# A change to a kernel

A Trainium2 kernel in raw Bass. Each change is traced through the code before it is run; then its result is given, and at the end why.

## The inputs

From the reference program:

~~~python
D_MODEL = 2048
BATCH = 1
SEQ = 256
DEPTH = 1
N_MIXERS = 4
GROUP_WIDTH = D_MODEL // N_MIXERS
N_HEADS_GLA = 4
N_HEADS_GDN = 4
N_POOL_GROUPS = 4
N_HEADS_FOX = 4
HEAD_DIM = GROUP_WIDTH // 4
GLA_KEY_DIM = HEAD_DIM // 2
GLA_GATE_RANK = 16
GLA_GATE_TAU = 16.0
GDN_CONV = 4
POOL_WINDOWS = (2, 4, 8, 16)
POOL_GROUP_DIM = GROUP_WIDTH // N_POOL_GROUPS
CHUNK = 64
FOX_BLOCK = 128
D_FF = 256 * int(math.ceil(8 * D_MODEL / 3 / 256))
FFN_CONV = 3
EPS = 1e-6
IN_SPLITS = (
    N_HEADS_GLA * GLA_KEY_DIM,
    N_HEADS_GLA * GLA_KEY_DIM,
    GROUP_WIDTH,
    GROUP_WIDTH,
    GLA_GATE_RANK,
    3 * GROUP_WIDTH,
    GROUP_WIDTH,
    N_HEADS_GDN,
    N_HEADS_GDN,
    GROUP_WIDTH,
    GROUP_WIDTH,
    GROUP_WIDTH,
    GROUP_WIDTH,
    N_HEADS_FOX,
)
IN_WIDTH = sum(IN_SPLITS)
SPLIT_IDX = tuple(sum(IN_SPLITS[:i + 1]) for i in range(len(IN_SPLITS) - 1))
HEAD_DIM_2 = 64
NSA_HEADS = 16
NSA_KV_HEADS = 2
NSA_HPG = NSA_HEADS // NSA_KV_HEADS
NEG = -1e30
def setup_inputs(seed=0):
    out = dict(first_inputs(seed))
    for name, value in second_inputs(seed + 1).items():
        if name != "x":
            out[name + "_2"] = value
    return out
def setup_inputs(seed=0):
    import zlib
    import numpy as np
    out = dict(_drawn_inputs(seed))
    spreads = {}
    factors = {'gla_w_lr': 3.4,
     'gla_b_lr': 8.0,
     'gla_norm': 4.491,
     'gdn_a_log': 6.163,
     'gdn_norm': 5.134,
     'pool_scale': 3.726,
     'fox_f_bias': 116.848,
     'ffn_conv_b': 8.0,
     'attn_norm_2': 7.218,
     'cmp_pos_k_2': 8.0,
     'sinks_2': 38.136,
     'ffn_norm_2': 41.7,
     'final_norm_2': 22.082,
     'cmp_pos_v_2': 8.0}
    for name, (base, spread) in spreads.items():
        noise = np.random.default_rng([zlib.crc32(name.encode()), seed]).standard_normal(out[name].shape)
        drawn = base * np.exp(spread * noise) if base else spread * noise
        out[name] = jnp.asarray(drawn.astype(out[name].dtype))
    for name, factor in factors.items():
        out[name] = (out[name] * factor).astype(out[name].dtype)
    return out
~~~

## The kernel

This version passes the check below. Parts that the changes do not touch are left out, as marked.

~~~python
from contextlib import ExitStack
import concourse.bass as bass
import numpy as np
from concourse import mybir
ALU = mybir.AluOpType
ACT = mybir.ActivationFunctionType
F32 = mybir.dt.float32
I32 = mybir.dt.int32
U32 = mybir.dt.uint32
X_AXIS = mybir.AxisListType.X
P = 128
T = 256
NT = T // P
D = 2048
KT = D // P
NB = 512
SLOTS = 4
KS = KT // SLOTS
HD = 128
DK = 64
CH = 64
SUB = 16
# ... lines 23 to 30 left out
QA, KC, VC, KSL, VSL, KW, VW, GATE, QB, KB, VB, W2 = 0, 1024, 1152, 1280, 1408, 1536, 1664, 1792, 1840, 2864, 2992, 3120
NCMP = 15
WINS = (2, 4, 8, 16)
BLK = {}
_b = 0
for _n, _c in (("in1", 12), ("out1", 4), ("up", 22), ("down", 11), ("in2", 7), ("out2", 4), ("wq", 4)):
    BLK[_n] = _b
    _b += _c
EVB = {"in1": 0, "out1": 12, "in2": 16, "out2": 23}
# ... lines 40 to 50 left out
def tables():
# ... lines 52 to 54 left out
    cols = {}
# ... lines 56 to 65 left out
    row, col = i[:, None] % CH, np.arange(CH)[None, :]
# ... lines 67 to 91 left out
    at, off = {}, 0
    for name, c in cols.items():
        at[name] = (off, c.shape[1])
        off += c.shape[1]
    return at, np.concatenate([np.asarray(c, np.float32) for c in cols.values()], axis=1)
# ... lines 97 to 114 left out
class Chain:
    def __init__(self, eng, at, own):
        self.eng, self.at, self.own, self.n, self.turn = eng, at, own, {}, None
    def __call__(self, ins, name=None, wait=True):
# ... lines 119 to 124 left out
    def begin(self, i, **per):
        self.per, self.turn, self.before = per, i, dict(self.n)
# ... lines 127 to 132 left out
def build(nc, a, out, scratch, shifted):
    ctx = ExitStack()
    sb = lambda n, s, d=F32: ctx.enter_context(nc.sbuf_tensor(n, s, d))
    sems = {}
    def sem(name):
        name = STEP_OF[name][0] if name in STEP_OF else name
        if name not in sems:
            sems[name] = ctx.enter_context(nc.semaphore(name))
        return sems[name]
    def at(name, n):
        return sem(name), n + STEP_OF[name][1] if name in STEP_OF else n
    tab = sb("tab", [P, TAB.shape[1]])
    tb = lambda name, w=None: tab[:, TAB_AT[name][0]:TAB_AT[name][0] + (w or TAB_AT[name][1])]
    ident = tb("ident")
# ... lines 147 to 153 left out
    hT = sb("hT", [P, KT, T])
    yT = sb("yT", [P, KT, T])
    xs = yT[:].rearrange("p k t -> p (k t)").rearrange("p (t d) -> p t d", t=NT)
    gates = sb("gates", [P, 2, D])
    proj = sb("proj", [P, NT, W1])
    c_col = sb("c_col", [P, KT])
    mod_col = sb("mod_col", [P, 64])
    stat = sb("stat", [P, 32])
    arena = sb("arena", [P, 12800])
    ps = ctx.enter_context(nc.psum_tensor("ps", [P, 8, NB], F32))
    flat_proj = proj[:].rearrange("p t n -> p (t n)")
    def carve(base, sizes):
        views, off = {}, 0
        for name, shape in sizes.items():
            n = int(np.prod(shape))
            v = base[:, off:off + n]
            if len(shape) == 2:
                v = v.rearrange("p (a b) -> p a b", b=shape[1])
            elif len(shape) == 3:
                v = v.rearrange("p (a b c) -> p a b c", b=shape[1], c=shape[2])
            views[name] = v
            off += n
        assert off <= base.shape[1], (off, base.shape)
        return views
# ... lines 178 to 182 left out
    w1v = {n: a[n].rearrange("(k p) n -> p k n", p=P) for n in ("w_in", "w_out", "ffn_w_gate", "ffn_w_up", "w_in_2", "w_out_2", "peer_wq_2")}
# ... lines 184 to 201 left out
    TURNS = [(FOX_Q, P, 2, "act"), (FOX_Q + 256, P, 2, "act"), (FOX_K, P, 2, "vec"), (FOX_K + 256, P, 2, "vec"),
# ... lines 203 to 212 left out
    part_y = arena[:, 11776:12800].rearrange("p (t n) -> p t n", t=NT)
    gdn |= carve(flat_proj, {"rows": (8, P), "erows": (8, P), "dT": (8, P), "LT": (8, P), "off": (8, P), "inv": (8, P), "invT": (8, P),
                             "X": (8, P), "attnT": (8, P), "wT": (8, P), "kb": (4, T)})
    gdn |= carve(hT[:].rearrange("p k t -> p (k t)"), {"k_end": (2, 8, P), "k_w": (8, P), "v_b": (8, P)})
    ffn = carve(arena[:], {"y": (1, NB), "y2": (2, NB), "gate": (4, T), "act": (2, 4, T)})
    p2 = flat_proj[:, 0:NT * W2].rearrange("p (t n) -> p t n", t=NT)
    DOWN = FF // P // SLOTS
    BRANCHES = ("slc", "win", "cmp", "ban")
    UNITS = [(t, br) for t in range(NT) for br in BRANCHES]
# ... lines 222 to 229 stand in the diff
        "w2": (2, P), "gate": (6, 16), "least": (NU, 2), "sum": (NU, 2), "sink": (NU, 2), "esink": (NU, 2)})
    kv_twice = yT[:].rearrange("p k t -> p (k t)")[:, 0:20 * P].rearrange("p (s m) -> p s m", m=P)
    TWICE = (KC, VC, KSL, KW, KB)
    rel = sb("rel", [32, 32])
    bias_rows = arena[0:32, 4 * 3 * MB:4 * 3 * MB + 384]
# ... lines 235 to 239 left out
    peer = carve(arena[:], {"q": (2, 2, T), "score": (HEADS, 2, P), "sum": (1, TOP * TOP), "hot": (TOP, TOP), "val": (2, TOP), "at_f": (2, TOP),
# ... lines 241 to 263 left out
    def _(sp):
        def load(name, dst, src):
            sp.dma_start(dst, src).then_inc(sem(name), 16)
# ... lines 267 to 270 left out
        def slot_load(view, u, s, first, cols, w, turn=0):
            if not first:
                sp.wait_ge(*at("unit_used", turn + (u + s - SLOTS + 1)))
            sp.dma_start(ring[:, s, :, 0:w], view[:, KS * s:KS * (s + 1), cols]).then_inc(sem(f"slot{s}"), 16)
        for name, (tile, r0, n) in VEC.items():
            src = {"norm_mix": "norm_mix", "norm_ffn": "norm_ffn", "attn_norm": "attn_norm_2", "ffn_norm2": "ffn_norm_2",
# ... lines 277 to 281 left out
        for j, (src, n) in enumerate((("fox_f_bias", 4), ("gdn_dt_bias", 4), ("gdn_a_log", 4), ("sinks_2", 16))):
            load("small_in", small[:, 4 * j:4 * j + n], a[src].partition_broadcast(P))
        def stream(view, blk, n, tail, col0=0):
            with sp.Fori(0, n) as i:
                for s in range(SLOTS):
                    slot_load(view, blk * SLOTS, s, False, bass.ds(i * NB + col0, NB), NB, i * SLOTS)
            if tail:
                for s in range(SLOTS):
                    slot_load(view, (blk + n) * SLOTS, s, False, slice(n * NB + col0, n * NB + col0 + tail), tail)
        def first_load(q, b):
            if q:
                sp.wait_ge(*at("unit_used", SLOTS * (q - 1) + b + 1))
# ... lines 294 to 302 stand in the diff
        sp.wait_ge(*at("gates_zero", 1))
        for g in range(2):
            load("gate_bias_in", gates[0:1, g, :], a["b_mod"].rearrange("(g n) -> g n", n=D)[2 + 3 * g:3 + 3 * g, :])
        sp.wait_ge(*at("bias_rows", 1))
        sp.dma_start(scratch, bias_rows).then_inc(sem("bias_saved"), 16)
# ... lines 308 to 310 left out
        stream(w1v["w_in"], BLK["in1"] + SLOTS, 7, W1 - SLOTS * FIRST - 7 * NB, SLOTS * FIRST)
        sp.wait_ge(*at("unit_used", SLOTS * BLK["out1"]))
        load("mixer_w_in", w_lr, a["gla_w_lr"])
        load("mixer_w_in", pool["pw"], a["pool_w"].rearrange("g c d -> c g d"))
        def out1_load(u):
            b, part = OUT1[u]
            if u >= SLOTS:
                sp.wait_ge(*at("unit_used", SLOTS * BLK["out1"] + u - SLOTS + 1))
            sp.dma_start(ring[:, u % SLOTS, :, :], w1v["w_out"][:, KS * part:KS * (part + 1), NB * b:NB * (b + 1)]).then_inc(sem(f"slot{u % SLOTS}"), 16)
# ... lines 320 to 322 left out
        for half in range(2):
# ... lines 324 to 337 left out
        with sp.Fori(0, DOWN) as i:
            for s in range(SLOTS):
                sp.wait_ge(*at("unit_used", i * SLOTS + (BLK["down"] * SLOTS + s - SLOTS + 1)))
# ... lines 341 to 355 left out
        sp.wait_ge(*at("unit_used", SLOTS * (BLK["wq"] + 4)))
        load("norm_in", out_gain, a["final_norm_2"].partition_broadcast(P))
        for t in range(NT):
            for half in range(2):
                cols = slice(D // 2 * half, D // 2 * (half + 1))
                sp.wait_ge(*at("out_row", 2 * t + half + 1))
# ... lines 362 to 364 left out
    def _(pool_eng):
        def mod_load(cols, j):
            pool_eng.dma_start(mod["ring"][:, j % 4], w_mod[:, 2 * j:2 * j + 2, cols]).then_inc(sem(f"mod_slot{j % 4}"), 16)
        for j in range(4):
            mod_load(slice(0, MB), j)
        pool_eng.memset(gates[:], 0.0).then_inc(sem("gates_zero"), 1)
        for j in range(4, MOD_UNITS):
            pool_eng.wait_ge(*at("mod_used", j - 3))
            mod_load(slice(0, MB), j)
        with pool_eng.Fori(1, 10) as i:
            for j in range(MOD_UNITS):
                pool_eng.wait_ge(*at("mod_used", i * MOD_UNITS + (j - 3)))
                pool_eng.sem_inc(sem("pool_turn"), 1)
                mod_load(bass.ds(i * MB, MB), j)
        plink = Chain(pool_eng, at, "pool_chain")
        pool_eng.wait_ge(*at("unit_used", SLOTS * BLK["out1"]))
# ... lines 381 to 386 left out
        pool_eng.wait_ge(g0, n0)
# ... lines 388 to 392 left out
        for g, win in enumerate(WINS):
            src = (pw, pw2)[g % 2]
# ... lines 395 to 397 left out
        pool_eng.wait_ge(*at("fox_out", 4))
        pool_eng.memset(proj[:, :, POOL_U:POOL_U + 1536], 0.0).then_inc(sem("far_zero"), 1)
        pool_eng.wait_ge(*at("mix_out", 4))
        for n in range(2):
            for j in range(MOD_UNITS):
                if n or j >= 4:
                    pool_eng.wait_ge(*at("mod_used", MOD_EARLY + n * MOD_UNITS + j - 3))
                pool_eng.dma_start(mod["late"][:, j % 4], w_mod[:, 2 * j:2 * j + 2, (10 + n) * MB:(11 + n) * MB]).then_inc(sem(f"mod_slot{j % 4}"), 16)
        def q_in(i, past):
            for k, col in enumerate((QA, QB)):
                ins = pool_eng.tensor_copy(hyb["q_in"][:, k], p2[:, :, bass.ds(i * P + (col + P * past), P)])
            ins.then_inc(sem("q_in"), 1)
        def scaled(i, past, u):
            t, br = UNITS[u]
            n = {"cmp": (7, 15)[t]}.get(br, P * (t + 1))
            pool_eng.wait_ge(*at("att_fac", at_unit(i, past, u + 1)))
            p = hyb["p"][:, u % 4, :, 0:n]
            pool_eng.tensor_tensor(p, p, hst["sum"][:, u, :].unsqueeze(2).to_broadcast([P, 2, n]), ALU.mult).then_inc(sem("att_p"), 1)
        def head_pair(i, past, more=True):
            for u in range(NU):
                scaled(i, past, u)
# ... lines 419 to 425 stand in the diff
            head_pair(i, 1)
        head_pair(0, 7, False)
        def gather(table, g, r, n):
            pool_eng.wait_ge(*at(f"free{n % ROWS}", n // ROWS + 1))
            pool_eng.indirect_dma_start(row_slots[n % ROWS], None, table, bass.IndirectOffsetOnAxis(expert[:, 0, TOP * g + r:TOP * g + r + 1], 0))\
                    .then_inc(sem(f"row{n % ROWS}"), 16)
        pool_eng.wait_ge(*at("experts", 1))
        for r in range(TOP):
            gather(a["peer_u_2"], 0, r, U_ROW(0, r))
        for g in range(GS):
            if g + 1 < GS:
                pool_eng.wait_ge(*at("experts", g + 2))
# ... lines 438 to 442 left out
    def _(act):
        link = Chain(act, at, "act_chain")
# ... lines 445 to 447 left out
        def norm(n, scaled=True):
            for t in range(NT):
                act.activation(xs[:, t], x[:, t], ACT.Square, accum_out=stat[:, t:t + 1]).then_inc(sem("squares"), 1)
            act.wait_ge(*at("mean_sq", n + 1))
            act.activation(stat[:, 4:6], stat[:, 2:4], ACT.Sqrt).then_inc(sem("root"), 1)
# ... lines 453 to 456 left out
            act.activation(xs[:, 1], x[:, 1], ACT.Copy, scale=stat[:, 7:8]).then_inc(sem("xs_act"), 1)
        def norm_cols(n, scale, shift):
            for g in range(0, 8, 2):
                act.wait_ge(*at("hT_turned", n * 8 + g + 1))
                for k in range(2):
                    f = 2 * g + k
                    ins = act.activation(hT[:, f, :], ps[:, g % 4, T * k:T * (k + 1)], ACT.Identity, scale=scale[:, f:f + 1],
                                         bias=shift[:, f:f + 1] if shift is not None else 0.0)
# ... lines 465 to 471 left out
        def evac(blk, n, dst, tail, tiles=1, col0=0, scale=None):
            def one(turn, cols, b, w):
                act.wait_ge(*at("unit_used", turn + SLOTS * (blk + b + 1)))
                pair = 2 * (b % 2)
                if scale is None:
                    ins = act.copy(dst[:, 0:tiles, cols], ps[:, pair:pair + tiles, 0:w])
                else:
                    ins = act.activation(dst[:, 0, cols], ps[:, pair, 0:w], ACT.Copy, scale=scale)
                ins.then_inc(sem("evac_act"), 1)
            with act.Fori(0, n // 2) as i:
                for b in range(2):
                    one(i * (2 * SLOTS), bass.ds(i * (2 * NB) + b * NB + col0, NB), b, NB)
            if n % 2:
                one(0, slice((n - 1) * NB + col0, n * NB + col0), n - 1, NB)
            if tail:
                one(0, slice(n * NB + col0, n * NB + col0 + tail), n, tail)
# ... lines 488 to 493 left out
        for g in range(8):
            act.wait_ge(*at("hT_turned", g + 1))
            act.copy(hT[:, 2 * g:2 * g + 2, :], ps[:, g % 4, :].rearrange("p (k t) -> p k t", k=2)).then_inc(sem("hT_raw"), 1)
# ... lines 497 to 501 left out
        for b in range(SLOTS):
            act.wait_ge(*at("unit_used", SLOTS * (SLOTS - 1) + b + 1))
            act.copy(proj[:, :, FIRST * b:FIRST * (b + 1)], ps[:, 2 * b:2 * b + 2, 0:FIRST]).then_inc(sem("evac_act"), 1)
# ... lines 505 to 524 left out
        for h in range(4):
            act.wait_ge(*at("fox_pT", h + 1))
            act.copy(fox["pT"][:, h, :], ps[:, 5 + h % 2, 0:384]).then_inc(sem("fox_pT_out"), 1)
# ... lines 528 to 551 left out
        def head_norm(m, sq):
# ... lines 553 to 557 left out
            act.activation(sq, sq, ACT.Exp, scale=-0.5).then_inc(sem("o_root"), 1)
# ... lines 559 to 580 left out
        act.activation(gdn["sq"], gdn["sq"], ACT.Exp, scale=-0.5).then_inc(sem("qk_root"), 1)
# ... lines 582 to 593 left out
        for n in range(8):
            src = ps[:, n // 4, P * (n % 4):P * (n % 4 + 1)]
# ... lines 596 to 611 left out
        def residual_evac(blk, ev, turned=None):
            for i in range(4):
                act.wait_ge(*at("unit_used", SLOTS * blk + (OUT1_LAST[i][2] if ev == EVB["out1"] else SLOTS * (i + 1))))
                if i or ev > 12:
                    act.wait_ge(*at("added", ev // 23 * 4 + i))
                act.copy(ffn["y"][:, 0, :], ps[:, 2 * (i % 2), :]).then_inc(sem("evac_act"), 1)
# ... lines 618 to 625 left out
        def conv_group(i):
            act.wait_ge(*at("unit_used", i * 8 + SLOTS * (BLK["up"] + 1)))
            act.wait_ge(*at("up_free", i + 1))
            for f in range(4):
                act.activation(ffn["gate"][:, f, :], ps[:, f, 0:T], ACT.Identity, scale=vcols[:, 2, bass.ds(i * 4 + f, 1)],
                               bias=vcols[:, 2, bass.ds(i * 4 + (44 + f), 1)]).then_inc(sem("conv_tap2"), 1)
# ... lines 632 to 642 left out
        with act.Fori(2, DOWN - 1, 2) as i:
            for par in range(2):
                act.wait_ge(*at("unit_used", i * SLOTS + SLOTS * (BLK["down"] - 1 + par)))
                act.copy(ffn["act"][:, par], act_store[:, bass.ds(i * 4 + 4 * par, 4), :]).then_inc(sem("staged"), 1)
        act.wait_ge(*at("unit_used", SLOTS * (BLK["down"] + DOWN - 2)))
        act.copy(ffn["act"][:, 0], act_store[:, 4 * (DOWN - 1):4 * DOWN, :]).then_inc(sem("staged"), 1)
        for g in range(4):
            raw_cols(2, g, 2 * g, vc("attn_norm", 0, 16))
        act.wait_ge(*at("x_done", 5))
        norm(2, scaled=False)
# ... lines 653 to 667 stand in the diff
            act.wait_ge(*at("att_max", at_unit(i, past, u + 1)))
            if br == "ban":
                act.activation(hst["esink"][:, u % NU, :], hst["sink"][:, u % NU, :], ACT.Exp)
            for h in range(2):
                ins = act.activation(hyb["p"][:, u % 4, h, 0:n], ps[:, u % 4, T * h:T * h + n], ACT.Exp, bias=hst["least"][:, u % NU, h:h + 1], scale=-1.0,
                                     accum_out=hst["sum"][:, u % NU, h:h + 1])
            ins.then_inc(sem("att_exp"), 1)
        def q_out(k):
            for h in range(2):
                r = slice(DK * h, DK * (h + 1))
                ins = act.activation(hyb["q"][r, k, h, :], ps[r, 4 + k, T:2 * T], ACT.Copy, scale=DK ** -0.5)
            ins.then_inc(sem("q_out"), 1)
        def turned_out(i, past, u, more):
# ... lines 681 to 684 left out
            if past or u >= 2:
                act.wait_ge(*at("att_pv", at_unit(i, past, u)))
            r, n = {"cmp": ((7, 15)[t], 2)}.get(br, (P, 2 * (t + 1)))
            act.copy(hyb["pT"][0:r, u % 2, 0:n, :], ps[0:r, 4 + u % 2, 0:P * n].rearrange("p (a b) -> p a b", b=P)).then_inc(sem("att_pT"), 1)
        act.wait_ge(*at("q_zero", 1))
# ... lines 690 to 695 stand in the diff
            act.wait_ge(*at("att_pv", at_unit(i, past, u + 2)))
            act.copy(yT[:, bass.ds(i + (past + 8 * k), 1), :], ps[:, 6 + k, 0:T].unsqueeze(1)).then_inc(sem("att_out"), 1)
        def head_pair(i, past, more=True):
            for u in range(NU):
                if u + 2 < NU or more:
# ... lines 701 to 720 left out
        def last_norm(t):
            for half in range(2):
                cols = slice(D // 2 * half, D // 2 * (half + 1))
                act.wait_ge(*at("x_done", 8 + 2 * t + half))
                act.activation(xs[:, t, cols], x[:, t, cols], ACT.Square, accum_out=stat[:, 2 * half + t:2 * half + t + 1]).then_inc(sem("squares"), 1)
            act.wait_ge(*at("mean_sq", 6 + t))
            act.activation(stat[:, 4 + t:5 + t], stat[:, 2 + t:3 + t], ACT.Sqrt, scale=1.0 / D, bias=stat[:, 30:31]).then_inc(sem("root"), 1)
        def take_head(h):
            if h % 2:
                act.wait_ge(*at("unit_used", SLOTS * (BLK["wq"] + h // 2 + 1)))
# ... lines 731 to 738 left out
            act.activation(peer["score"][:, h], scored[:, 0], ACT.Copy, scale=stat[:, 6:7]).then_inc(sem("score_out"), 1)
            act.activation(later[:, 2 * h:2 * h + 2, :], scored[:, 1], ACT.Copy, scale=stat[:, 7:8]).then_inc(sem("later_out"), 1)
# ... lines 741 to 746 left out
        for g in range(GS):
            act.wait_ge(*at("h_done", g + 1))
            h = peer["h"][:, 0, TOP * g:TOP * (g + 1)]
            act.activation(h, h, ACT.Gelu_apprx_tanh).then_inc(sem("h_gelu"), 1)
# ... lines 751 to 753 left out
            for j, r in enumerate(by_pe(g)):
                act.activation(diag[:, j, :], ident, ACT.Copy, scale=peer["weight"][:, 0, TOP * g + r:TOP * g + r + 1]).then_inc(sem("diag_out"), 1)
# ... lines 756 to 764 left out
    def _(pe):
# ... lines 766 to 796 left out
        def project(lhs, blk, ev, n, tail, by_vec=True, begin=None):
            def one(i, step, b, w, between=None):
                pe.wait_ge(*at("evac_act", i * step + (ev + b + 1)))
                if by_vec:
                    pe.wait_ge(*at("evac_vec", i * step + (ev + b + 1)))
                for s in range(SLOTS):
                    if between:
                        between(b, s)
                    pe.wait_ge(sem(f"slot{s}"), i * (16 * step) + 16 * (blk + b + 1))
                    for k in range(KS):
                        for t in range(NT):
                            ins = pe.matmul(ps[:, 2 * (b % 2) + t, 0:w], lhs[:, KS * s + k, P * t:P * (t + 1)], ring[:, s, k, 0:w],
                                            start=(s == 0 and k == 0), stop=(s == SLOTS - 1 and k == KS - 1))
                    ins.then_inc(sem("unit_used"), 1)
            alone = 0
            if begin:
                alone, between = begin
                for b in range(alone):
                    one(0, 0, b, NB, between)
            if alone < n - n % 2:
                with pe.Fori(alone // 2, n // 2) as i:
                    one(i, 2, 0, NB)
                    one(i, 2, 1, NB)
            if n % 2:
                one(0, 0, n - 1, NB)
            if tail:
                one(0, 0, n, tail)
# ... lines 824 to 836 left out
        for q in range(SLOTS):
# ... lines 838 to 840 left out
            for b in range(SLOTS):
# ... lines 842 to 846 left out
                ins.then_inc(sem("unit_used"), 1)
        project(hT, BLK["in1"] + SLOTS, EVB["in1"] + SLOTS, 7, W1 - SLOTS * FIRST - 7 * NB, by_vec=False)
        def turn(g, banks=4):
            col, w, tiles, _ = TURNS[g]
# ... lines 851 to 857 left out
        pe.wait_ge(*at("evac_act", EVB["out1"] + 2))
        pe.wait_ge(*at("evac_vec", EVB["out1"] + 2))
# ... lines 860 to 873 left out
        for h in range(4):
            bank = (4, 7)[h % 2]
# ... lines 876 to 878 left out
            pe.matmul(ps[:, bank, P:3 * P], fox["q"][:, h, P:T], fox["k"][:, h, :], start=True, stop=True).then_inc(sem("fox_score"), 1)
        mod_sums(MOD_EARLY, 0, 32, ps[:, 3, :], True)
        def fox_values(h):
            bank = (4, 7)[h % 2]
# ... lines 883 to 886 left out
            pT = fox["pT"][:, h, :]
            pe.matmul(ps[:, bank, 0:P], v[0], pT[:, 0:P], start=True, stop=True)
            pe.matmul(ps[:, bank, P:T], v[0], pT[:, P:2 * P], start=True, stop=False)
            pe.matmul(ps[:, bank, P:T], v[1], pT[:, 2 * P:3 * P], start=False, stop=True).then_inc(sem("fox_o"), 1)
# ... lines 891 to 903 left out
        for g in range(4):
            src = (pool["w"], pool["w2"])[g % 2]
# ... lines 906 to 916 left out
        def out1_unit(u, bank, start=False, stop=False):
# ... lines 918 to 922 left out
            ins.then_inc(sem("unit_used"), 1)
# ... lines 924 to 942 left out
        for n in range(4):
            g, half = n // 2, n % 2
# ... lines 945 to 1081 left out
        for i, (b, first, end) in enumerate(OUT1_LAST):
            pe.wait_ge(*at("evac_act", EVB["out1"] + i + 1))
            pe.wait_ge(*at("evac_vec", EVB["out1"] + i + 1))
# ... lines 1085 to 1090 left out
        def up_group(i, last=False):
            for m, free in enumerate(("gate_free", "up_free")):
                pe.wait_ge(sem(free), i + 1)
                for s in range(SLOTS):
                    if last and m == 1 and s == 2:
                        ffn_gate_sums()
                    pe.wait_ge(sem(f"slot{s}"), i * 32 + 16 * (BLK["up"] + m + 1))
# ... lines 1098 to 1101 left out
                    ins.then_inc(sem("unit_used"), 1)
# ... lines 1103 to 1114 left out
        def down_group(i, j, par, start, stop):
            pe.wait_ge(*at("staged", i + (j + 1)))
            for s in range(SLOTS):
                pe.wait_ge(sem(f"slot{s}"), i * 16 + 16 * (BLK["down"] + j + 1))
                for t in range(NT):
                    for n in range(4):
                        ins = pe.matmul(ps[:, 2 * n + t, :], ffn["act"][:, par, s, P * t:P * (t + 1)], ring[:, s, n, :],
                                        start=(start and s == 0), stop=(stop and s == SLOTS - 1))
                ins.then_inc(sem("unit_used"), 1)
        down_group(0, 0, 0, True, False)
        with pe.Fori(1, DOWN - 2, 2) as i:
            down_group(i, 0, 1, False, False)
# ... lines 1127 to 1160 stand in the diff
            if past or u >= 4:
                pe.wait_ge(*at("att_exp", at_unit(i, past, u - 2)))
            if u in (NU, NU + 3):
                pe.wait_ge(*at("q_out", i * 2 + (2 * past + 3 + u // (NU + 3))))
            for h in range(2):
                if br == "cmp":
                    n = (7, 15)[t]
                    keys = hyb["kc"][:, g, 0:n]
                else:
                    n = P * (t + 1)
                    keys = hyb["kT"][:, 2 * ("slc", "win", "ban").index(br) + g, 0:n]
# ... lines 1172 to 1181 stand in the diff
                pe.wait_ge(*at("att_pT", at_unit(i, past, u)))
            if more and u in (2, 3):
                if u == 2:
                    pe.wait_ge(*at("q_in", i + (past + 2)))
                turn_q(u - 2)
            pe.wait_ge(*at("att_p", at_unit(i, past, u + 1)))
# ... lines 1188 to 1193 left out
        def values(i, past, u):
# ... lines 1195 to 1202 left out
            for h in range(2):
                cols = slice(DK * (1 - h), DK * (1 - h) + P)
                for k in range(1 if br == "cmp" else t + 1):
# ... lines 1206 to 1209 left out
                    else:
                        v, w = hyb["v"][:, ("slc", "win", "ban").index(br), 2 * k + g, cols], hyb["pT"][:, u % 2, (t + 1) * h + k, :]
                    ins = pe.matmul(dst, v, w, start=first, stop=(br in ("cmp", "ban") and h == 1 and (br == "cmp" or k == t)))
            ins.then_inc(sem("att_pv"), 1)
        def head_pair(i, past, more=True):
            for u in range(NU):
                if u + 4 < NU or more:
                    score(i, past, u + 4)
                turn_p(i, past, u, more)
                if u:
# ... lines 1220 to 1229 stand in the diff
        head_pair(0, 0)
        with pe.Fori(0, 2) as i:
            head_pair(i, 1)
        head_pair(0, 3)
        head_pair(0, 4)
# ... lines 1235 to 1255 left out
        def ask_head(h, more):
            if h == 1:
                pe.wait_ge(*at("hT_act", 16))
                pe.wait_ge(*at("keys_in", 16))
                pe.wait_ge(*at("evac_act", EVB["out2"] + 2 + 3))
# ... lines 1261 to 1263 left out
                pe.wait_ge(*at("keys_out", 1))
# ... lines 1265 to 1267 left out
            for s in range(SLOTS):
# ... lines 1269 to 1272 left out
                if h % 2 == 0:
                    pe.wait_ge(*at(f"slot{s}", 16 * (BLK["wq"] + h // 2 + 1)))
                for k in range(KS):
                    for f in range(2):
                        col = P * (2 * (h % 2) + f)
                        ins = pe.matmul(ps[:, 4 + 2 * (h % 2) + f, 0:T], ring[:, s, k, col:col + P], hT[:, KS * s + k, :],
                                        start=(s == 0 and k == 0), stop=(s == SLOTS - 1 and k == KS - 1))
                if h % 2:
                    ins.then_inc(sem("unit_used"), 1)
# ... lines 1282 to 1305 left out
    def _(vec):
        link = Chain(vec, at, "vec_chain")
        vec.memset(stat[:, 14:15], 0.0).then_inc(sem("evac_vec"), 2 + EVB["out1"])
        vec.memset(stat[:, 15:16], 0.0).then_inc(sem("evac_act"), 2)
        vec.memset(stat[:, 30:31], EPS).then_inc(sem("eps_in"), 1)
        def norm_mean(n):
            vec.wait_ge(*at("squares", 2 * n + 2))
            vec.tensor_scalar(stat[:, 2:4], stat[:, 0:2], 1.0 / D, EPS, ALU.mult, ALU.add).then_inc(sem("mean_sq"), 1)
        def norm(n, scaled=True):
# ... lines 1315 to 1317 left out
            vec.reciprocal(stat[:, 6:8], stat[:, 4:6]).then_inc(sem("rstd"), 1)
            vec.wait_ge(*at("rstd", n + 1))
            if scaled:
                vec.tensor_scalar(xs[:, 0], x[:, 0], stat[:, 6:7], None, ALU.mult).then_inc(sem("xs_vec"), 1)
        def norm_cols(n, scale, shift):
            for g in range(1, 8, 2):
                vec.wait_ge(*at("hT_turned", n * 8 + g + 1))
                for k in range(2):
                    f = 2 * g + k
                    bank = ps[:, g % 4, T * k:T * (k + 1)]
# ... lines 1328 to 1332 left out
        def evac(blk, n, dst, tail, scale):
            def one(turn, cols, b, w):
                vec.wait_ge(*at("unit_used", turn + SLOTS * (blk + b + 1)))
                vec.tensor_scalar(dst[:, 1, cols], ps[:, 2 * (b % 2) + 1, 0:w], scale, None, ALU.mult).then_inc(sem("evac_vec"), 1)
            with vec.Fori(0, n // 2) as i:
                for b in range(2):
                    one(i * (2 * SLOTS), bass.ds(i * (2 * NB) + b * NB, NB), b, NB)
            if n % 2:
                one(0, slice((n - 1) * NB, n * NB), n - 1, NB)
            if tail:
                one(0, slice(n * NB, n * NB + tail), n, tail)
# ... lines 1344 to 1389 left out
        vec.wait_ge(*at("evac_act", EVB["out1"] + 2))
# ... lines 1391 to 1396 left out
        link(vec.scalar_tensor_tensor(out=fox["e"], in0=fox["z"], scalar=-1.0, in1=fox["z"], op0=ALU.mult, op1=ALU.max), "abs_z")
# ... lines 1398 to 1403 left out
        link(vec.scalar_tensor_tensor(out=fox["z"], in0=fox["z"], scalar=0.0, in1=fox["l"], op0=ALU.min, op1=ALU.subtract), "fox_lf")
# ... lines 1405 to 1414 left out
        for h in range(4):
            bank = (4, 7)[h % 2]
# ... lines 1417 to 1444 left out
        link(vec.scalar_tensor_tensor(out=gla["e"], in0=gla["z"], scalar=-1.0, in1=gla["z"], op0=ALU.mult, op1=ALU.max), "abs_z")
        vec.wait_ge(*at("ln_z", 2))
        link(vec.scalar_tensor_tensor(out=gla["z"], in0=gla["z"], scalar=0.0, in1=gla["e"], op0=ALU.min, op1=ALU.subtract))
# ... lines 1448 to 1462 left out
        def pair(n):
            g, half = n // 2, n % 2
            blocks = lambda v: gla[v][:, g, :].rearrange("p (b t) -> p b t", t=SUB)
# ... lines 1466 to 1534 left out
        link(vec.scalar_tensor_tensor(out=gdn["e"], in0=gdn["z"], scalar=-1.0, in1=gdn["z"], op0=ALU.mult, op1=ALU.max), "abs_z")
# ... lines 1536 to 1544 left out
        link(vec.scalar_tensor_tensor(out=gdn["z"], in0=gdn["z"], scalar=0.0, in1=gdn["g"], op0=ALU.max, op1=ALU.add))
        vec.wait_ge(*at("gdn_alog", 1))
        link(vec.scalar_tensor_tensor(out=by_tile(gsm("g")), in0=by_tile(gsm("z")), scalar=-1.0,
                                      in1=gdn["decay"].to_broadcast([P, NT, 4]), op0=ALU.mult, op1=ALU.mult), "gdn_g")
# ... lines 1549 to 1554 left out
        def out1_part(i, units, bank, name):
            vec.wait_ge(*at("unit_used", SLOTS * BLK["out1"] + units))
# ... lines 1557 to 1568 left out
        link(vec.scalar_tensor_tensor(out=q4, in0=q4, scalar=HD ** -0.5, in1=gdn["sq"][:, 0:4, :], op0=ALU.mult, op1=ALU.mult), "qk_norm")
# ... lines 1570 to 1640 left out
        vec.memset(stat[:, 13:14], 0.0).then_inc(sem("gate_free"), 1)
        vec.memset(stat[:, 12:13], 0.0).then_inc(sem("up_free"), 1)
        vec.memset(stat[:, 11:12], 0.0).then_inc(sem("ffn_credit"), 1)
        def residual_add(blk, ev, gate):
            for i in range(4):
                c, end = (OUT1_LAST[i][0], OUT1_LAST[i][2]) if gate is not None else (i, SLOTS * (i + 1))
                r = slice(NB * c, NB * (c + 1))
                vec.wait_ge(*at("unit_used", SLOTS * blk + end))
# ... lines 1649 to 1652 left out
                    link(vec.tensor_tensor(x[:, 1, r], x[:, 1, r], ps[:, 2 * (i % 2) + 1, :], ALU.add), "evac_vec")
                vec.wait_ge(*at("evac_act", ev + i + 3))
# ... lines 1655 to 1665 left out
        def conv_group(i, past=0):
# ... lines 1667 to 1676 left out
            vec.wait_ge(*at("unit_used", i * 8 + (8 * past + SLOTS * (BLK["up"] + 2))))
# ... lines 1678 to 1689 left out
        vec.wait_ge(*at("unit_used", SLOTS * (BLK["down"] + DOWN)))
        for n in range(4):
            r = slice(NB * n, NB * (n + 1))
            for t in range(NT):
                ins = vec.tensor_tensor(ffn["y2"][:, t, :], ps[:, 2 * n + t, :], gates[:, 1, r], ALU.mult)
# ... lines 1695 to 1697 left out
        vec.tensor_copy(stat[:, 8:10], stat[:, 6:8])
        vec.wait_ge(*at("norm_in", 16))
        vec.wait_ge(*at("hT_turned", 20))
        for t in range(NT):
            ins = vec.scalar_tensor_tensor(out=x[:, t], in0=x[:, t], scalar=stat[:, 6 + t:7 + t], in1=gates[:, 0, :], op0=ALU.mult, op1=ALU.mult)
        link(ins, "x_done")
# ... lines 1704 to 1743 stand in the diff
            vec.wait_ge(*at("att_score", at_unit(i, past, u + 1)))
            m = hst["least"][:, u % NU, :]
            off = P * (1 - t)
            cols = slice(off + 31, T, 16) if br == "cmp" else slice(off, off + n)
            bias = hyb["bias"][:, bass.ds(i * 2 + (2 * (past + u // NU) + (16 if br == "ban" else 0)), 2), cols]
            scores = ps[:, u % 4, :].rearrange("p (h k) -> p h k", h=2)[:, :, 0:n]
            link(vec.scalar_tensor_tensor(out=scores, in0=scores, scalar=-1.0, in1=bias, op0=ALU.mult, op1=ALU.add))
# ... lines 1751 to 1853 left out
        def last_mean(t):
            vec.wait_ge(*at("squares", 12 + 2 * t))
            vec.tensor_tensor(stat[:, 2 + t:3 + t], stat[:, 2 + t:3 + t], stat[:, t:t + 1], ALU.add).then_inc(sem("mean_sq"), 1)
# ... lines 1857 to 1924 left out
~~~

## The check

Each version is built for the chip and then run in the instruction-level simulator with its race detector on. The run must end, and the outputs must be finite and agree with the reference within bounds. A version can fail by a data race, a semaphore race, a deadlock, NaN or inf, wrong values, a read of memory that it has not written, or a refusal by the build. The simulator fills memory that was never written with NaN and refuses most reads of bytes that still belong to an earlier tile.

## Change 1, to the kernel above

~~~diff
--- before.py
+++ after.py
@@ -222,8 +222,11 @@
     NU = len(UNITS)
     at_unit = lambda i, past, u: i * NU + (past * NU + u)
     kv_head = lambda past, u: (past + u // NU) // 4
-    hyb = carve(arena[:], {"bias": (32, T), "v": (3, 4, 192), "pT": (2, 4, P)})
-    hyb |= carve(hT[:].rearrange("p k t -> p (k t)"), {"xk": (8, P), "kT": (6, T), "q": (2, 2, T), "hid": (2, 30), "kc": (2, 15)})
+    hyb = carve(arena[:], {"bias": (32, T), "v": (3, 4, 192), "pT": (2, 4, P), "q": (2, 2, T)})
+    hyb["xk"] = hyb["q"].rearrange("p a b t -> p (a b t)").rearrange("p (a b) -> p a b", b=P)
+    hyb |= carve(gates[:, 1, :], {"kT": (6, T), "hid": (2, 30), "kc": (2, 15)})
+    IN2 = (2, 3, 5, 4, 0, 1, 6)
+    in2_cols = lambda pos: slice(NB * IN2[pos], min(NB * IN2[pos] + NB, W2))
     hyb |= carve(flat_proj[:, NT * W2:], {"w1": (2, 16, P), "v_cmp": (2, 192), "q_in": (2, NT, P)})
     hyb["p"] = hyb["w1"].rearrange("p a b c -> p (a b c)")[:, 0:8 * T].rearrange("p (s h t) -> p s h t", s=4, h=2)
     hst = carve(vrows[:].rearrange("p a b -> p (a b)"), {
@@ -294,9 +297,9 @@
             sp.dma_start(ring[:, b, :, 0:FIRST], w1v["w_in"][:, KS * q:KS * (q + 1), FIRST * b:FIRST * (b + 1)]).then_inc(sem(f"slot{b}"), 16)
         def in2_loads(first, end):
             for b in range(first, end):
-                w = min(NB, W2 - NB * b)
+                w = min(NB, W2 - NB * IN2[b])
                 for q in range(SLOTS):
-                    slot_load(w1v["w_in_2"], (BLK["in2"] + b) * SLOTS, q, False, slice(NB * b, NB * b + w), w)
+                    slot_load(w1v["w_in_2"], (BLK["in2"] + b) * SLOTS, q, False, in2_cols(b), w)
         sp.wait_ge(*at("mod_used", 2))
         for b in range(SLOTS):
             first_load(0, b)
@@ -419,7 +422,8 @@
                 if u == 0 and more:
                     pool_eng.wait_ge(*(at("att_turned", at_unit(i, past, -3)) if past else at("q_turned", 1)))
                     q_in(i, past + 1)
-        pool_eng.wait_ge(*at("kv_twice", 1))
+        pool_eng.wait_ge(*at("evac_act", EVB["in2"] + 2 + 5))
+        pool_eng.wait_ge(*at("evac_vec", EVB["in2"] + 2 + 5))
         q_in(0, 0)
         head_pair(0, 0)
         with pool_eng.Fori(0, 6) as i:
@@ -653,15 +657,22 @@
         act.wait_ge(*at("x_done", 6))
         norm(3, scaled=False)
         act.wait_ge(*at("xs_vec", 3))
-        evac(BLK["in2"], 6, p2, W2 - 6 * NB, scale=stat[:, 8:9])
-        act.wait_ge(*at("evac_vec", EVB["out2"] + 2))
-        act.wait_ge(*at("evac_act", EVB["out2"] + 2))
+        def in2_evac(pos):
+            act.wait_ge(*at("unit_used", SLOTS * (BLK["in2"] + pos + 1)))
+            cols = in2_cols(pos)
+            act.activation(p2[:, 0, cols], ps[:, 2 * (pos % 2), 0:cols.stop - cols.start], ACT.Copy, scale=stat[:, 8:9]).then_inc(sem("evac_act"), 1)
+        in2_evac(0)
+        in2_evac(1)
+        for m in range(2):
+            act.wait_ge(*at("cmp_hid", m + 1))
+            act.activation(hyb["hid"][:, m, :], ps[:, (7, 4)[m], 0:30], ACT.Gelu_apprx_tanh).then_inc(sem("cmp_gelu"), 1)
+        in2_evac(2)
+        act.wait_ge(*at("evac_vec", EVB["in2"] + 2 + 2))
         for t in range(NT):
             act.activation(hst["gate"][:, 3 * t:3 * t + 3, :], p2[:, t, GATE:GATE + 48].rearrange("p (h b) -> p b h", b=3), ACT.Sigmoid)\
                .then_inc(sem("gate_sig"), 1)
-        for m in range(2):
-            act.wait_ge(*at("cmp_hid", m + 1))
-            act.activation(hyb["hid"][:, m, :], ps[:, 2 + m, 0:30], ACT.Gelu_apprx_tanh).then_inc(sem("cmp_gelu"), 1)
+        in2_evac(3)
+        in2_evac(4)
         def softmax_exp(i, past, u):
             t, br = UNITS[u % NU]
             n = {"cmp": (7, 15)[t]}.get(br, P * (t + 1))
@@ -690,6 +701,8 @@
         act.wait_ge(*at("q_turned", 1))
         for k in range(2):
             q_out(k)
+        in2_evac(5)
+        in2_evac(6)
         for u in range(2):
             softmax_exp(0, 0, u)
         def attended(i, past, k, u):
@@ -1127,34 +1140,53 @@
             down_group(i, 1, 0, False, False)
         down_group(0, DOWN - 2, 1, False, False)
         down_group(0, DOWN - 1, 0, False, True)
-        def in2_cols(b, q):
+        def turn_kv(i, bank):
+            for g in range(2):
+                for t in range(NT):
+                    ins = pe.transpose(ps[:, bank, T * g + P * t:T * g + P * (t + 1)], kv_twice[:, 4 * i + 2 * t + g, :], ident)
+            ins.then_inc(sem("kv_turned"), 1)
+        def turn_q(k):
+            for t in range(NT):
+                ins = pe.transpose(ps[:, 4 + k, T + P * t:T + P * (t + 1)], hyb["q_in"][:, k, t, :], ident)
+            return ins
+        def in2_between(b, q):
             if b == 0:
                 for g in ((0, 1), (2, 3), (), ())[q]:
                     pe.wait_ge(*at("x_done", 2 + g))
                     raw_turn(2, g, 2 * g)
                 pe.wait_ge(*at("hT_act", 8 + q + 1))
-        project(hT, BLK["in2"], EVB["in2"], 6, W2 - 6 * NB, begin=(2, in2_cols))
+            if (b, q) == (1, 2):
+                pe.wait_ge(*at("kv_twice", 1))
+                for i in range(3):
+                    turn_kv(i, 4 + i)
+            if (b, q) == (2, 2):
+                pe.wait_ge(*at("cmp_w_in", 16 * 6))
+                for m in range(2):
+                    pe.wait_ge(*at("xk", 8))
+                    for j in range(16):
+                        half, c = j // 8, 8 * (j // 8) + j % 8
+                        ins = pe.matmul(ps[:, (7, 4)[m], 0:30], hyb["w1"][:, m, j, :], hyb["xk"][:, 4 * half + 2 * m:4 * half + 2 * m + 2, c:c + 113:8],
+                                        start=(j == 0), stop=(j == 15))
+                    ins.then_inc(sem("cmp_hid"), 1)
+            if (b, q) == (3, 2):
+                pe.wait_ge(*at("cmp_gelu", 2))
+                pe.matmul(ps[:, 7, 0:30], hst["w2"][:, 0, :], hyb["hid"][:, 0, :], start=True, stop=True)
+                for g in range(2):
+                    ins = pe.matmul(ps[0:NCMP, 4, DK * g:DK * (g + 1)], hyb["hid"][:, 1, NCMP * g:NCMP * (g + 1)], hst["w2"][:, 1, 0:DK], start=True, stop=True)
+                ins.then_inc(sem("cmp_kv"), 1)
+                pe.wait_ge(*at("kv_twice", 2))
+                for i in range(3, 5):
+                    turn_kv(i, 2 + i)
+            if (b, q) == (5, 2):
+                pe.wait_ge(*at("kv_out", 1))
+                pe.wait_ge(*at("q_in", 1))
+                for k in range(2):
+                    ins = turn_q(k)
+                ins.then_inc(sem("q_turned"), 1)
+        project(hT, BLK["in2"], EVB["in2"], 6, W2 - 6 * NB, begin=(6, in2_between))
         pe.wait_ge(*at("evac_act", EVB["out2"] + 2))
         pe.wait_ge(*at("evac_vec", EVB["out2"] + 2))
-        pe.wait_ge(*at("kv_twice", 1))
-        for i, bank in enumerate((0, 1, 4, 5, 6)):
-            for g in range(2):
-                for t in range(NT):
-                    ins = pe.transpose(ps[:, bank, T * g + P * t:T * g + P * (t + 1)], kv_twice[:, 4 * i + 2 * t + g, :], ident)
-            ins.then_inc(sem("kv_turned"), 1)
-        pe.wait_ge(*at("cmp_w_in", 16 * 6))
-        for m in range(2):
-            pe.wait_ge(*at("xk", 4 * m + 4))
-            for j in range(16):
-                half, c = j // 8, 8 * (j // 8) + j % 8
-                ins = pe.matmul(ps[:, 2 + m, 0:30], hyb["w1"][:, m, j, :], hyb["xk"][:, 4 * half + 2 * m:4 * half + 2 * m + 2, c:c + 113:8], start=(j == 0), stop=(j == 15))
-            ins.then_inc(sem("cmp_hid"), 1)
-        pe.wait_ge(*at("cmp_gelu", 2))
-        pe.matmul(ps[:, 0, 0:30], hst["w2"][:, 0, :], hyb["hid"][:, 0, :], start=True, stop=True)
-        for g in range(2):
-            ins = pe.matmul(ps[0:NCMP, 1, DK * g:DK * (g + 1)], hyb["hid"][:, 1, NCMP * g:NCMP * (g + 1)], hst["w2"][:, 1, 0:DK], start=True, stop=True)
-        ins.then_inc(sem("cmp_kv"), 1)
-        pe.wait_ge(*at("kv_out", 1))
+        pe.wait_ge(*at("kv_out", 2))
         def score(i, past, u):
             t, br = UNITS[u % NU]
             g = kv_head(past, u)
@@ -1172,10 +1204,6 @@
                 dst = ps[:, u % 4, T * h:T * h + n]
                 ins = pe.matmul(dst, hyb["q"][:, int(br == "ban"), h, P * t:P * (t + 1)], keys, start=True, stop=True)
             ins.then_inc(sem("att_score"), 1)
-        def turn_q(k):
-            for t in range(NT):
-                ins = pe.transpose(ps[:, 4 + k, T + P * t:T + P * (t + 1)], hyb["q_in"][:, k, t, :], ident)
-            return ins
         def turn_p(i, past, u, more):
             t, br = UNITS[u]
             if past or u >= 2:
@@ -1220,10 +1248,6 @@
                     values(i, past, u - 1)
                 elif past:
                     values(i, past - 1, NU - 1)
-        pe.wait_ge(*at("q_in", 1))
-        for k in range(2):
-            ins = turn_q(k)
-        ins.then_inc(sem("q_turned"), 1)
         pe.wait_ge(*at("q_out", 2))
         for u in range(4):
             score(0, 0, u)
@@ -1704,40 +1728,59 @@
         norm(3, scaled=False)
         vec.tensor_tensor(stat[:, 8:10], stat[:, 8:10], stat[:, 6:8], ALU.mult).then_inc(sem("xs_vec"), 1)
         vec.wait_ge(*at("xs_vec", 3))
-        evac(BLK["in2"], 6, p2, W2 - 6 * NB, stat[:, 9:10])
         for k, name in enumerate(("att_exp", "att_turned", "att_pT", "att_pv", "att_out")):
             vec.memset(stat[:, 17 + k:18 + k], 0.0).then_inc(sem(name), 1)
-        vec.wait_ge(*at("evac_act", EVB["out2"] + 2))
-        vec.wait_ge(*at("evac_vec", EVB["out2"] + 2))
-        for i, col in enumerate(TWICE):
-            for t in range(NT):
-                src = p2[:, t, col:col + 2 * DK].rearrange("p (g d) -> p g d", g=2).unsqueeze(2).to_broadcast([P, 2, 2, DK])
-                ins = vec.tensor_copy(kv_twice[:, 4 * i + 2 * t:4 * i + 2 * t + 2, :].rearrange("p g (c d) -> p g c d", c=2), src)
-        link(ins, "kv_twice")
-        vec.memset(hyb["v"], 0.0)
-        vec.memset(hyb["v_cmp"], 0.0)
-        link(vec.memset(hyb["q"], 0.0), "q_zero")
-        for kind in range(3):
+        def in2_evac(pos):
+            vec.wait_ge(*at("unit_used", SLOTS * (BLK["in2"] + pos + 1)))
+            cols = in2_cols(pos)
+            link(vec.tensor_scalar(p2[:, 1, cols], ps[:, 2 * (pos % 2) + 1, 0:cols.stop - cols.start], stat[:, 9:10], None, ALU.mult), "evac_vec")
+        def twice(kinds, blocks):
+            vec.wait_ge(*at("evac_act", EVB["in2"] + 2 + blocks))
+            for i in kinds:
+                for t in range(NT):
+                    src = p2[:, t, TWICE[i]:TWICE[i] + 2 * DK].rearrange("p (g d) -> p g d", g=2).unsqueeze(2).to_broadcast([P, 2, 2, DK])
+                    ins = vec.tensor_copy(kv_twice[:, 4 * i + 2 * t:4 * i + 2 * t + 2, :].rearrange("p g (c d) -> p g c d", c=2), src)
+            link(ins, "kv_twice")
+        def keys_out(kind, bank):
+            vec.wait_ge(*at("kv_turned", kind + 3))
+            return vec.tensor_copy(hyb["kT"][:, 2 * kind:2 * kind + 2, :], ps[:, bank, :].rearrange("p (g t) -> p g t", g=2))
+        def values_in(kind):
             for t in range(NT):
                 ins = vec.tensor_copy(hyb["v"][:, kind, 2 * t:2 * t + 2, DK:2 * DK], p2[:, t, VCOL[kind]:VCOL[kind] + 2 * DK].rearrange("p (g d) -> p g d", g=2))
-        link(ins)
+            return ins
+        link.n["evac_vec"] = EVB["in2"] + 2
+        in2_evac(0)
+        twice((0, 1, 2), 1)
+        vec.memset(hyb["v"], 0.0)
+        link(vec.memset(hyb["v_cmp"], 0.0))
+        keys_out(0, 6)
         for m in range(2):
-            vec.wait_ge(*at("kv_turned", m + 1))
-            src = ps[:, m, :].rearrange("p (g b j o) -> p (g b) j o", g=2, j=8, o=2)
+            src = ps[:, 4 + m, :].rearrange("p (g b j o) -> p (g b) j o", g=2, j=8, o=2)
             for half in range(2):
                 dst = hyb["xk"][:, 4 * half + 2 * m:4 * half + 2 * m + 2, :].rearrange("p g (b j) -> p (g b) j", j=8)
                 pos = vc(("pos_k", "pos_v")[m], 8 * half, 8).unsqueeze(1).to_broadcast([P, 32, 8])
                 for o, r in enumerate((slice(0, DK), slice(DK, P))):
                     link(vec.tensor_tensor(dst[r], src[r, :, :, o], pos[r], ALU.add), "xk")
-        for kind in range(3):
-            vec.wait_ge(*at("kv_turned", kind + 3))
-            ins = vec.tensor_copy(hyb["kT"][:, 2 * kind:2 * kind + 2, :], ps[:, 4 + kind, :].rearrange("p (g t) -> p g t", g=2))
+        in2_evac(1)
+        in2_evac(2)
+        twice((3, 4), 3)
+        values_in(0)
+        link(values_in(1))
+        vec.wait_ge(*at("cmp_hid", 2))
+        link(vec.memset(hyb["q"], 0.0), "q_zero")
+        in2_evac(3)
         vec.wait_ge(*at("cmp_kv", 1))
-        vec.tensor_copy(hyb["kc"], ps[:, 0, 0:30].rearrange("p (g c) -> p g c", g=2))
-        link(vec.tensor_copy(hyb["v_cmp"][0:NCMP, :, DK:2 * DK], ps[0:NCMP, 1, 0:P].rearrange("p (g d) -> p g d", g=2)), "kv_out")
+        vec.tensor_copy(hyb["kc"], ps[:, 7, 0:30].rearrange("p (g c) -> p g c", g=2))
+        vec.tensor_copy(hyb["v_cmp"][0:NCMP, :, DK:2 * DK], ps[0:NCMP, 4, 0:P].rearrange("p (g d) -> p g d", g=2))
+        keys_out(1, 5)
+        link(keys_out(2, 6), "kv_out")
         vec.wait_ge(*at("gate_sig", 2))
         for t in range(NT):
             link(vec.tensor_scalar(hst["gate"][:, 3 * t, :], hst["gate"][:, 3 * t, :], tb("cmp_valid")[:, t:t + 1], None, ALU.mult))
+        for pos in range(4, 7):
+            in2_evac(pos)
+        vec.wait_ge(*at("evac_act", EVB["in2"] + 2 + 7))
+        link(values_in(2), "kv_out")
         def row_max(i, past, u):
             t, br = UNITS[u % NU]
             n = {"cmp": (7, 15)[t]}.get(br, P * (t + 1))
~~~

### Trace

1. Hunks in order.
 - Carve: `q` moves to the arena, `xk` aliases it, and `kT`, `hid`, `kc` move to `gates[:, 1, :]`. The block order becomes `IN2 = (2, 3, 5, 4, 0, 1, 6)`.
 - SP: in2 loads take the permuted columns.
 - Pool: the first `q_in` waits for five evacuations on each side.
 - ACT: the evacuations are split around the gelus and the gate sigmoid, and the own-engine and vector full waits go. Banks 7 and 4 feed gelu.
 - PE: the kv turns, compression matmuls and q turns move inside the projection, in banks 4 to 7. `kv_out` is now waited at 1 and 2.
 - Vector: evacuation is interleaved with `twice`, `xk`, `keys_out`, `values_in`. `kv_twice` and `kv_out` count to 2.

2. Space. The arena holds 8192 + 2304 + 1024 + 1024 = 12544 of 12800 floats. `gates[:, 1, :]` holds 1536 + 60 + 30 = 1626 of 2048. `xk` is 8·128 = 1024, the same as `q` at 2·2·256. All fit.

3. Could `kT` overwrite a live gate? The printed reader of `gates[:, 1, r]` is the vector engine's down residual, earlier on the engine that writes `kT`. `x_done` uses `gates[:, 0, :]`. The `hid` write by ACT follows `cmp_hid`, long after that. No printed conflict is visible. Some of the other arena tail users are left out.

4. Columns by position: 0 gives 1024:1536 (KC, VC, KSL, VSL). 1 gives 1536:2048 (KW, VW, GATE, start of QB). 2 gives 2560:3072 (end of QB, KB, part of VB). 3 gives 2048:2560. 4 and 5 give QA. 6 gives 3072:3120. `twice((0,1,2),1)` needs 1024:1408, covered by position 0. `twice((3,4),3)` needs KW and KB, covered by 1 and 2. `values_in(2)` reads VB up to 3120 after all seven. Pool's first `q_in` reads 0:128 and 1840:1968, covered by positions 4 and 1.

5. Can the PE lock up? Block b waits for `ev+b+1`, that is evacuation b-2 given the baseline of 2.
 - (1,2) needs `kv_twice` 1, which needs evacuation 0 only.
 - (2,2) needs `xk` 8. The loops give 2·2·2 = 8 increments before the vector engine reaches `in2_evac(1)`.
 - (3,2) needs `cmp_gelu` 2, and `kv_twice` 2, which needs evacuations 1 and 2 from blocks already complete.
 - (5,2) needs `kv_out` 1, and `q_in` 1, which needs evacuation 4. The vector engine reaches it after `gate_sig` 2, which ACT issues before `in2_evac(3)`.
 - The tail block, 6, needs evacuation 4; the final waits need 6 and `kv_out` 2.
 No cycle is found. With `begin=(6, ...)`, `6 < 6` skips the Fori and the tail is 48 wide.

6. Does `cmp_w_in` at (2,2) depend on a load that SP issues after the later in2 blocks? The calls of `in2_loads` and these loads are left out, so this stays open. So does whether `STEP_OF` packs `kv_twice` or `kv_out` with fixed counts.

7. PSUM banks. The projection owns 0 to 3. Turns 0 to 2 go to 4, 5, 6. `cmp_hid` m=1 overwrites bank 4 after `xk` 8, by which time the vector engine has read it. `cmp_kv` writes 7 and 4 after `cmp_gelu` 2. Turns 3 and 4 go to 5 and 6 after `kv_twice` 2, later than the `xk` reads and `keys_out(0, 6)`. `turn_q` writes 4 and 5 after `kv_out` 1, which follows the reads of `kc`, `v_cmp` and both keys. Every bank is handed over by a wait.

8. `xk` against `q`: `vec.wait_ge(*at("cmp_hid", 2))` stands before `vec.memset(hyb["q"], 0.0)`, and that count is on the last matmul reading `xk`. ACT then waits for `q_zero` before `q_out`. The order holds. `p` over `w1` is written only after scores, later still.

9. Now same-engine reads on the vector side. Each `in2_evac` is a `link(..., "evac_vec")` with its count preset to `EVB["in2"] + 2`, so the chain waits before `twice` or `values_in` reads `p2[:, 1]`. The act half is waited through `evac_act`. Nothing is open here.

10. The same question on ACT. `in2_evac(1)` writes `p2[:, 0, 1536:2048]` and increments `evac_act` to `EVB["in2"] + 4`. The sigmoid with t=0 reads `p2[:, 0, 1792:1840]`. The old code had `act.wait_ge(*at("evac_act", EVB["out2"] + 2))` in front of it, the engine waiting for its own write. The new code has only `act.wait_ge(*at("evac_vec", EVB["in2"] + 2 + 2))`, which covers t=1.

11. Does another wait on ACT imply completion of its position 1 write?
 - `cmp_hid` comes from PE block 2, which waited for `evac_act >= ev+3`, position 0 only.
 - `in2_evac(2)` waits for `unit_used` of block 2, again behind position 0 only.
 - Vector position 1 needs `unit_used` of block 1, and vector work before it waited for `evac_act` at position 0.
 - Block 3 is the first to wait for ACT's position 1, and nothing ACT waits for before the sigmoid comes from block 3.
 So no semaphore path leads from the write to the read. Two gelus and one more evacuation lie between, none waited on by ACT itself.

12. Is program order enough? The Trainium skill's VectorE page says that drain does not make a same-engine read-after-write safe, and reports stale reads for a ScalarE accumulator output too. It also says that one intervening op removed the effect on the vector engine, so silicon values would probably be right. A race detector works from ordering, and the kernel's style (the `Chain` class, own-engine waits on `evac_act`, `rstd`, `xs_vec`) is built around needing one.

13. Other ACT reads of its own data: `q_out` and `in2_evac(5)` read PSUM, gelu reads PSUM, and stat column 8 comes from the vector engine under `xs_vec` 3. Only the t=0 sigmoid is exposed.

14. Weighing: dataflow, columns, banks and progress hold on the printed lines. The one fault is the unordered ACT write then read of `p2[:, 0, GATE]`, present on every schedule since no wait covers it. The forecast is a data race report at the gate sigmoid; hidden load order or step tables come second as a possible hang.

Verdict before the run: it fails with a data race (chance of passing: 27 in 100).

### Result

The version failed with a data race.

~~~text
RaceCondition: Single-core race (core 0)
READ(proj) without proper synchronization with prior op WRITE(proj) which is Activation instruction #253, but this READ is only synchronized with Activation instructions through #252.
Prior Instruction I-3248 : ACT Activation wait:S[unit_used]>=204 out=[dt.float32@proj_set+1536:[[11320, 128], [1, 512]]] in=[dt.float32@ps_set+1024:[[4096, 128], [1, 512]], 0, dt.float32@stat_set+8:[[32, 128], [1, 1]], 0] func=ActivationFunctionType.Copy  update:S[evac_act]++1
Current Instruction I-3256 : ACT Activation wait:S[evac_vec]>=20 out=[dt.float32@vrows_set+256:[[512, 128], [1, 48]]] in=[dt.float32@proj_set+1792:[[11320, 128], [1, 3], [3, 16]], 0, 1, 0] func=ActivationFunctionType.Sigmoid  update:S[gate_sig]++1
~~~

## Trying a fix

Steps 10 and 11 found it: prior I-3248 (`unit_used` 204, `proj` offset 1536) is `in2_evac(1)`, Activation #253; the t=0 sigmoid I-3256 waits only for `evac_vec` 20. ACT must wait for its own evacuations there; counting all three issued leaves none outstanding.

~~~diff
--- before.py
+++ after.py
@@ -669,4 +669,5 @@
         in2_evac(2)
         act.wait_ge(*at("evac_vec", EVB["in2"] + 2 + 2))
+        act.wait_ge(*at("evac_act", EVB["in2"] + 2 + 3))
         for t in range(NT):
             act.activation(hst["gate"][:, 3 * t:3 * t + 3, :], p2[:, t, GATE:GATE + 48].rearrange("p (h b) -> p b h", b=3), ACT.Sigmoid)\
~~~

The count 16 + 2 + 3 = 21 is reached only when positions 0, 1 and 2 have landed on ACT, so the sigmoid's read of `proj` at 1792 follows the write. All three are issued before the wait and position 3 after it, so no deadlock or uncounted increment is added. The remaining risk is a later fault in left-out lines, such as `STEP_OF` counts or load order; the printed handovers otherwise hold. Chance of passing: 86 in 100.

The patched version passed the check.

The run confirms that waiting for ACT's own evacuations closes the race; the patched version was not run on a chip. It adds more order than needed: the t=0 sigmoid reads only columns 1792:1840, all in position 1, so by the printed code count 20 would order it after that write. Count 21 also orders the sigmoids after `in2_evac(2)`, which writes 2560:3072. The printed lines show no second ACT read that lacks a wait for ACT's own write.

## Why change 1 failed

The message sets the deciding rule: on ACT, a read needs synchronization with an earlier write of its own engine, and issue order does not count. Before the change, `act.wait_ge(*at("evac_act", EVB["out2"] + 2))` covered that write, though ACT's wait for `unit_used` of the tail block, behind PE's own wait on `evac_act`, already had.

Chip harm is unclear. The VectorE page of the Trainium skill reports that one intervening DVE op removed a stale read; two gelus and `in2_evac(2)` intervene here, on ScalarE, where that result need not carry over.

The trace in hindsight. The forecast of a data race at the gate sigmoid was right. Steps 10 and 11 decided it, and both hold: step 10 found the lost own-engine wait and the columns, and step 11 showed that no path through another engine replaces it.

Step 12's "silicon values would probably be right" is a guess carried from VectorE to ScalarE. Step 9 rests on the left-out body of `Chain`, and step 3 on left-out users of `gates`. Step 6 left open the placement of the `in2_loads` calls, the `cmp_w_in` loads and the `STEP_OF` counts. The patched version passes with one added wait, so none of them fails the check.

To carry over. When a change splits a run of evacuations and replaces a full wait with partial ones, check every read on an engine of data that the same engine wrote: a wait on the other engine's counter covers only the other engine's half, unless that engine had waited, itself or through another engine, for this engine's write.
